# A change to a kernel

A Trainium2 kernel in Tile. Each change is traced through the code before it is run; then its result is given, and at the end why.

## The inputs

From the reference program:

~~~python
D_MODEL = 1024
BATCH = 1
SEQ = 1024
DEPTH = 2
DEC_BATCH = 8
DEC_SEQ = 8
PAST_LEN = 8192
PAGE_SIZE = 128
N_MIXERS = 2
N_CONV_LAYERS = (DEPTH + 1) // 2
N_SSM_LAYERS = DEPTH // 2
CONV_WIDTH = 31
GROUP_SIZE = 16
N_GROUPS = D_MODEL // GROUP_SIZE
STATE_DIM = 64
D_FF = int(math.ceil(8 * D_MODEL / 3 / 256)) * 256
EPS = 1e-6
DT_MIN = 1e-3
DT_MAX = 1e-1
kernel_name = "hybrid_conformer_conv_s5_decoder_step"
~~~

The reference program's inputs, by name, type and shape:

~~~text
x_prompt: float32 [1, 1024, 1024]
x_sample: float32 [8, 8, 1024]
cache_conv: float32 [1, 8, 30, 1024]
state_ssm_re: float32 [1, 8, 64, 64]
state_ssm_im: float32 [1, 8, 64, 64]
norm_mix: float32 [2, 1024]
norm_ffn: float32 [2, 1024]
norm_final: float32 [1024]
conv_w_pw1: float32 [1, 1024, 2048]
conv_b_pw1: float32 [1, 2048]
conv_w_dw: float32 [1, 31, 1024]
conv_b_dw: float32 [1, 1024]
conv_ln_g: float32 [1, 1024]
conv_ln_b: float32 [1, 1024]
conv_w_pw2: float32 [1, 1024, 1024]
ssm_lam_re: float32 [1, 64, 64]
ssm_lam_im: float32 [1, 64, 64]
ssm_log_dt: float32 [1, 64]
ssm_b_re: float32 [1, 64, 64, 16]
ssm_b_im: float32 [1, 64, 64, 16]
ssm_c_re: float32 [1, 64, 16, 64]
ssm_c_im: float32 [1, 64, 16, 64]
ssm_d: float32 [1, 1024]
ssm_w_glu: float32 [1, 1024, 2048]
ssm_b_glu: float32 [1, 2048]
ffn_w_gate: float32 [2, 1024, 2816]
ffn_w_up: float32 [2, 1024, 2816]
ffn_w_down: float32 [2, 2816, 1024]
~~~

## The kernel

This version passes the check below. Parts that the changes do not touch are left out, as marked.

~~~python
import math
from contextlib import ExitStack, contextmanager
import concourse.bass as bass
import concourse.tile as tile
from concourse import mybir
from concourse._compat import with_exitstack
F32 = mybir.dt.float32
F32R = mybir.dt.float32r
I32 = mybir.dt.int32
AF = mybir.ActivationFunctionType
ALU = mybir.AluOpType
P = 128
D = 1024
NFB = D // P
SEQ = 1024
NB, NS = 8, 8
L = 8
NCK = SEQ // L
NCOL = NB + NCK
NT = L * NCOL
DFF = 2816
NFF = DFF // P
W = 31
HIST = W - 1
WIN = HIST + NS
NM = 5
PADC = NM - 1
LAG = 2
G, C, PS = 64, 16, 64
GF = P // C
GU = GF // 2
NU = G // GU
NLV = 7
EPS = 1e-6
TB = 102
CH = ((0, 408), (408, 408), (816, 272))
K_GM0, K_GF0, K_GM1, K_GF1, K_GFIN = 0, 8, 16, 24, 32
K_B1V, K_B1G, K_BDW, K_LNG, K_LNB, K_BGV, K_BGG = 40, 48, 56, 64, 72, 80, 88
K_TAP = 96
K_DREP = K_TAP + NFB * W
K_GREP = K_DREP + G
K_MC = K_GREP + G
K_MJ = K_MC + C
K_SIG = K_MJ + L
K_KR, K_KI = K_SIG + 1, K_SIG + 2
K_ID = K_SIG + 4
K_RJ = K_ID + P
NK = K_RJ + P + L
@with_exitstack
def decoder_kernel(ctx: ExitStack, tc: tile.TileContext, A):
    nc = tc.nc
    V, S, PE, GP, SP = nc.vector, nc.scalar, nc.tensor, nc.gpsimd, nc.sync
    cpool = ctx.enter_context(tc.tile_pool(name="cpool", bufs=1))
    spool = ctx.enter_context(tc.tile_pool(name="spool", bufs=2))
    wpool = ctx.enter_context(tc.tile_pool(name="wpool", bufs=3))
    bpool = ctx.enter_context(tc.tile_pool(name="bpool", bufs=32))
    psum = ctx.enter_context(tc.tile_pool(name="psum", bufs=6, space=bass.MemoryType.PSUM))
    paux = ctx.enter_context(tc.tile_pool(name="paux", bufs=2, space=bass.MemoryType.PSUM))
    dram = ctx.enter_context(tc.tile_pool(name="dram", bufs=1, space=bass.MemoryType.DRAM))
    cst = cpool.tile([P, NK], F32, name="cst")
    ident = cst[:, K_ID : K_ID + P]
    ones = cpool.tile([P, P], F32, name="ones")
    GP.memset(ones, 1.0)
    def big(name, dt=F32):
        return bpool.tile([P, NT], dt, tag="big", name=name)
    def claim(t):
        GP.memset(t[:, :1], 0.0)
    @contextmanager
    def later(n):
        at = tc.cur_priority
        tc.cur_priority = at + n
        yield
        tc.cur_priority = at
    def col(k, i=0):
        return cst[:, k + i : k + i + 1]
    def mm_bank(name):
        return psum.tile([P, 512], F32, tag="mm", name=name)
    def aux_bank(name):
        return paux.tile([P, 512], F32, tag="aux", name=name)
    def banks(name):
        return [mm_bank(f"{name}_{i}") for i in range(3)]
    def fetch_weight(src, name):
        w = wpool.tile([P, D], F32, tag="w", name=name, bufs=2)
        SP.dma_start(w, src)
        return w, name
    def split_weight(w, name):
        wh = wpool.tile([P, D], F32R, tag="wh", name=f"{name}h")
        S.activation(wh, w, AF.Copy)
        wl = wpool.tile([P, D], F32R, tag="wl", name=f"{name}l")
        V.tensor_sub(wl, w, wh.bitcast(F32))
        return wh, wl
    def load_weight(src, name):
        return split_weight(*fetch_weight(src, name))
    def product(ps, w, wcols, x, first, last, chunks=range(len(CH))):
        wh, wl = w[0][:, wcols], w[1][:, wcols]
        for i, (a, b) in enumerate(((wh, x[0]), (wh, x[1]), (wl, x[0]))):
            for c in chunks:
                o, n = CH[c]
                PE.matmul(ps[c][:, :n], a, b[:, o : o + n], start=first and i == 0, stop=last and i == 2)
    def kcols(k):
        return slice(k * P, (k + 1) * P)
    def split_scaled(x, gain, name):
        h = big(f"{name}h", F32R)
        S.activation(h, x, AF.Copy, scale=gain)
        lo = big(f"{name}l", F32R)
        V.scalar_tensor_tensor(lo, x, gain, h.bitcast(F32), op0=ALU.mult, op1=ALU.subtract)
        return h, lo
    def split(x, name):
        h = big(f"{name}h", F32R)
        S.activation(h, x, AF.Copy)
        lo = big(f"{name}l", F32R)
        V.tensor_sub(lo, x, h.bitcast(F32))
        return h, lo
    def blocks_of(o, n):
        return [(b, min(TB, o + n - b)) for b in range(o, o + n, TB)]
    def feature_sum(accs, o, n, scale, add, name):
        bl = blocks_of(o, n)
        ps = aux_bank(f"{name}ps")
        for c, (b, m) in enumerate(bl):
            for i, acc in enumerate(accs):
                PE.matmul(
                    ps[:m, c : c + 1], acc[:, b : b + m], ones[:, 0:1], start=i == 0, stop=i == len(accs) - 1
                )
        s = spool.tile([TB, len(bl)], F32, tag="st", name=f"{name}s", bufs=6)
        m = bl[-1][1]
        nf = len(bl) if m == TB else len(bl) - 1
        if m < TB:
            GP.memset(s, 1.0)
            V.tensor_scalar(s[:m, nf:], ps[:m, nf : nf + 1], scale, add, op0=ALU.mult, op1=ALU.add)
        V.tensor_scalar(s[:, :nf], ps[:TB, :nf], scale, add, op0=ALU.mult, op1=ALU.add)
        return s
    def inv_sqrt(s, name):
        sh = list(s.shape)
        q, t = [spool.tile(sh, F32, tag="st", name=f"{name}{i}", bufs=6) for i in "qt"]
        V.tensor_scalar(q.bitcast(I32), s.bitcast(I32), -0.5, float(0x5F3759DF), op0=ALU.mult, op1=ALU.add)
        for _ in range(3):
            V.tensor_mul(t, q, s)
            V.scalar_tensor_tensor(t, t, -0.5, q, op0=ALU.mult, op1=ALU.mult)
            V.scalar_tensor_tensor(q, t, 1.5, q, op0=ALU.add, op1=ALU.mult)
        return q
    def diagonal(q, o, n, name, pool=None):
        if pool is None:
            dg = big(f"{name}dg")
        else:
            dg = pool.tile([P, CH[0][1]], F32, tag="dg", name=f"{name}dg", bufs=2)
        bl = blocks_of(o, n)
        nf = len(bl) if bl[-1][1] == TB else len(bl) - 1
        V.tensor_mul(
            dg[:TB, : nf * TB].rearrange("p (c t) -> p c t", t=TB),
            ident[:TB, :TB].unsqueeze(1).to_broadcast([TB, nf, TB]),
            q[:, :nf].unsqueeze(2).to_broadcast([TB, nf, TB]),
        )
        if nf < len(bl):
            m = bl[-1][1]
            V.tensor_mul(dg[:TB, nf * TB : n], ident[:TB, :m], q[:, nf : nf + 1].to_broadcast([TB, m]))
        return dg
    def spread(q, out, o, n, name, pool=None, at=0):
        dg = diagonal(q, o, n, name, pool)
        for i, (co, cn) in enumerate(CH):
            if o <= co < o + n:
                ps = aux_bank(f"{name}p{i}")
                PE.matmul(ps[:, :cn], ones[:TB], dg[:TB, co - o : co - o + cn], start=True, stop=True)
                S.activation(out[:, co - at : co - at + cn], ps[:, :cn], AF.Copy)
    def spread_steps(q, ps, o, n, name):
        dg = diagonal(q, o, n, name)
        for j in range(o // NCOL, (o + n) // NCOL):
            PE.matmul(
                ps[:, :NCOL],
                cst[:TB, K_RJ + L - j : K_RJ + L - j + P],
                dg[:TB, j * NCOL - o : (j + 1) * NCOL - o],
                start=j == 0,
                stop=j == L - 1,
            )
    class SquareSum:
        def __init__(self, name, engines=(V,), piece=big):
            self.name, self.engines, self.piece, self.out, self.k = name, engines, piece, None, 0
            self.acc = [None] * len(engines)
        def add(self, x, fb, o=0, n=NT):
            c = slice(o, o + n)
            e = fb % len(self.engines)
            if self.acc[e] is None:
                self.acc[e] = big(f"{self.name}acc{e}")
            if fb == e:
                S.activation(self.acc[e][:, c], x[:, c], AF.Square)
            else:
                self.k += 1
                t = self.piece(f"{self.name}sq{self.k}")
                S.activation(t[:, :n], x[:, c], AF.Square)
                self.engines[e].tensor_add(self.acc[e][:, c], self.acc[e][:, c], t[:, :n])
        def inv(self, o, n):
            nm = f"{self.name}_{o}"
            return inv_sqrt(feature_sum(self.acc, o, n, 1.0 / D, EPS, nm), nm)
        def rstd(self, o=0, n=NT):
            if self.out is None:
                self.out = big(f"{self.name}b")
            spread(self.inv(o, n), self.out, o, n, f"{self.name}_{o}")
            return self.out
    xt = []
    SP.dma_start(cst, A["cst"])
    first_w = []
    for fb in range(NFB):
        t = big(f"x{fb}")
        SP.dma_start(t, A["xT"][fb * P : (fb + 1) * P])
        xt.append(t)
        if fb < 2:
            first_w.append(fetch_weight(A["pw1"][fb * NFB], f"p{'vg'[fb]}0"))
    xn = []
    for fb in range(NFB):
        xn.append(split_scaled(xt[fb], col(K_GM0, fb), f"c{fb}"))
        if fb < 2:
            first_w[fb] = split_weight(*first_w[fb])
    ss = SquareSum("r0")
    for fb in range(NFB):
        ss.add(xt[fb], fb)
    rs = ss.rstd()
    ssm = {}
    def ssm_parameters():
        cp = [P, G]
        n = [0]
        scratch = [[big(f"scr{i}"), 0] for i in range(3)]
        e, et = big("epow"), big("epowT")
        for t in [t for t, _ in scratch] + [e, et]:
            claim(t)
        def small(keep=False, w=1):
            if keep:
                n[0] += 1
                return cpool.tile(cp, F32, name=f"sk{n[0]}")
            place = next(p for p in scratch if p[1] + w <= NT // G)
            t, o = place
            place[1] = o + w
            return t[:, o * G : (o + w) * G]
# ... lines 232 to 258 left out
        V.tensor_scalar(q, q, magic, None, op0=ALU.subtract)
# ... lines 260 to 266 left out
        V.tensor_scalar(r, r, -pi, pi, op0=ALU.max, op1=ALU.min)
        m8 = small(True)
        V.tensor_mul(m8, mag, mag)
        V.tensor_mul(m8, m8, m8)
# ... lines 271 to 273 left out
        V.tensor_scalar(fh, fh, 768.0, None, op0=ALU.subtract)
# ... lines 275 to 277 left out
        zc = cpool.tile([P, NLV, G], F32, name="zc")
        zs = cpool.tile([P, NLV, G], F32, name="zs")
# ... lines 280 to 283 left out
        V.tensor_scalar(tq, tr, magic, None, op0=ALU.add)
        V.tensor_scalar(tq, tq, magic, None, op0=ALU.subtract)
# ... lines 286 to 289 left out
        V.tensor_scalar(tq, tr, magic, None, op0=ALU.add)
        V.tensor_scalar(tq, tq, magic, None, op0=ALU.subtract)
# ... lines 292 to 294 left out
        for y, x in ((tq, tr), (a, r)):
            V.tensor_scalar(y, x, -1.0, None, op0=ALU.mult)
            V.tensor_tensor(y, y, x, op=ALU.max)
            V.tensor_scalar(y, y, -1.0, math.pi / 2, op0=ALU.mult, op1=ALU.add)
        den, inv, t1 = small(), small(), small()
        V.tensor_mul(den, lr, lr)
        V.tensor_mul(t1, li, li)
        V.tensor_add(den, den, t1)
        V.reciprocal(inv, den)
        sn, cs = small(), small()
        S.activation(sn, r, AF.Sin)
        S.activation(cs, a, AF.Sin)
        S.activation(zsf, tr, AF.Sin)
        S.activation(zcf, tq, AF.Sin)
        V.tensor_scalar(zsf, zsf, col(K_SIG), None, op0=ALU.mult)
        ar, ai = small(), small()
        V.tensor_mul(ar, mag, cs)
        V.tensor_mul(ai, mag, sn)
        nr, cfr, cfi, t2 = small(), small(), small(), small()
        V.tensor_scalar(nr, ar, 1.0, None, op0=ALU.subtract)
        V.tensor_mul(den, den, inv)
        V.tensor_scalar(den, den, -1.0, 2.0, op0=ALU.mult, op1=ALU.add)
        V.tensor_mul(den, den, inv)
        V.tensor_mul(cfr, nr, lr)
        V.tensor_mul(t1, ai, li)
# ... lines 320 to 324 left out
        V.tensor_mul(cfi, cfi, den)
        kcr, kci = small(True), small(True)
        V.tensor_scalar(t1, cfi, col(K_KI), None, op0=ALU.mult)
        V.scalar_tensor_tensor(kcr, cfr, col(K_KR), t1, op0=ALU.mult, op1=ALU.add)
        V.tensor_scalar(t1, cfr, col(K_KI), None, op0=ALU.mult)
        V.scalar_tensor_tensor(kci, cfi, col(K_KR), t1, op0=ALU.mult, op1=ALU.subtract)
        def cmul(outr, outi, xr, xi):
            V.tensor_mul(t1, xr, ar)
            V.tensor_mul(t2, xi, ai)
            V.tensor_sub(outr, t1, t2)
            V.tensor_mul(t1, xr, ai)
            V.tensor_mul(t2, xi, ar)
            V.tensor_add(outi, t1, t2)
        Ar = cpool.tile([P, G, L + 1], F32, name="Ar")
        Ai = cpool.tile([P, G, L + 1], F32, name="Ai")
        V.tensor_copy(Ar[:, :, 0], col(K_KR).to_broadcast(cp))
        V.tensor_copy(Ai[:, :, 0], col(K_KI).to_broadcast(cp))
        for t in range(L):
            cmul(Ar[:, :, t + 1], Ai[:, :, t + 1], Ar[:, :, t], Ai[:, :, t])
        p8, q8 = small(True), small(True)
        V.tensor_copy(p8[:PS], Ar[:PS, :, L])
        V.tensor_copy(p8[PS:], Ai[PS:, :, L])
# ... lines 347 to 353 left out
        ed = dram.tile([2, C, L, G, P], F32, name="edup")
        ssm.update(Ar=Ar, Ai=Ai, m8=m8, zc=zc, zs=zs, kcr=kcr, kci=kci, p8=p8, q8=q8, e=e, et=et, ed=ed)
        for nm in ("v1", "w1", "tt", "tc", "ts"):
            ssm[nm] = [dram.tile([P, D], F32, name=f"st_{nm}{fb}") for fb in range(NFB)]
    def transpose_powers():
        e, et = ssm["e"], ssm["et"]
        for b in range(2):
            ps = aux_bank(f"et{b}")
            for j in range(4):
                jj = b * 4 + j
                PE.transpose(ps[:, j * P : (j + 1) * P], e[:, jj * P : (jj + 1) * P], ident)
            S.activation(et[:, b * 512 : (b + 1) * 512], ps, AF.Copy)
    def replicate_powers(c0, n):
        et, ed = ssm["et"], ssm["ed"]
        for c in range(c0, c0 + n):
            for r in range(2):
                SP.dma_start(
                    ed[r, c].rearrange("j g h -> g j h"),
                    et[r * G : (r + 1) * G, : L * P].rearrange("g (j h) -> g j h", h=P),
                )
    def ssm_tables(pool, u):
        fb, half = u // 2, u % 2
# ... lines 376 to 378 left out
        def buf():
            n[0] += 1
            return pool.tile([P, 576], F32, tag="b", name=f"b{u}_{n[0]}")
        def keep(t, kind):
            SP.dma_start(ssm[kind][fb][:, half * 512 : (half + 1) * 512], t[:, :512])
# ... lines 384 to 397 left out
        bc = pool.tile([P, 5, GU, C], F32, tag="bc", name=f"bc{u}", bufs=2)
# ... lines 399 to 406 left out
        w1 = buf()
        S.activation(w1[:, :512].rearrange("p (g c t) -> p g c t", c=C, t=L), wev[:, :, :, 1:], AF.Copy)
        keep(w1, "w1")
        x0, x1 = [pool.tile([P, GU, C], F32, tag="x0", name=f"x{u}_{i}", bufs=4) for i in range(2)]
# ... lines 411 to 416 left out
        S.activation(
            xr[:, :512].rearrange("p (g c j) -> p g c j", c=C, j=L),
            x0.unsqueeze(3).to_broadcast([P, GU, C, L]),
            AF.Copy,
        )
        ps = aux_bank(f"kr{u}")
        for g in range(GU):
            PE.matmul(ps[:, g * P : (g + 1) * P], xr[:, g * P : (g + 1) * P], wev[:, g, :, :L], start=True, stop=True)
        dd = pool.tile([P, GU, C], F32, tag="x0", name=f"dd{u}", bufs=4)
        V.tensor_mul(
# ... lines 427 to 434 left out
        tv = tt[:, :512].rearrange("p (gc i) -> p gc i", i=L)
        V.tensor_scalar(tv, kv, col(K_MJ, 0), None, op0=ALU.mult)
        for s in range(1, L):
            V.scalar_tensor_tensor(
                tv[:, :, s:], kv[:, :, : L - s], col(K_MJ, s), tv[:, :, s:], op0=ALU.mult, op1=ALU.add
            )
        keep(tt, "tt")
# ... lines 442 to 464 left out
    with tc.tile_pool(name="conv", bufs=2) as cv:
        def pointwise(fb):
            if fb == 0:
                wv, wg = first_w
            else:
                wv = load_weight(A["pw1"][fb], f"pv{fb}")
                wg = load_weight(A["pw1"][NFB + fb], f"pg{fb}")
            pv, pg = banks(f"pv{fb}"), banks(f"pg{fb}")
            if fb == 0:
                for k in range(NFB):
                    product(pv, wv, kcols(k), xn[k], k == 0, k == NFB - 1)
                    product(pg, wg, kcols(k), xn[k], k == 0, k == NFB - 1)
            else:
                for p, w in ((pv, wv), (pg, wg)):
                    for k in range(NFB):
                        product(p, w, kcols(k), xn[k], k == 0, k == NFB - 1)
            v, sg = big(f"v{fb}"), big(f"sg{fb}")
            for p, (o, n) in zip(pv, CH):
                V.tensor_mul(v[:, o : o + n], p[:, :n], rs[:, o : o + n])
            for p, (o, n) in zip(pg, CH):
                V.tensor_mul(sg[:, o : o + n], p[:, :n], rs[:, o : o + n])
            S.activation(sg, sg, AF.Sigmoid, bias=col(K_B1G, fb))
            V.scalar_tensor_tensor(v, v, col(K_B1V, fb), sg, op0=ALU.add, op1=ALU.mult)
            return v
        def toeplitz(wr, fb, q):
            shp = [P, 2 * NM, C, L]
            t = cv.tile(shp, F32, tag="tz", name=f"tz{fb}_{q}", bufs=3)
            (V if fb >= NFB - 2 and q % 2 else GP).tensor_mul(
                t,
                wr[:, q * 2 * NM : (q + 1) * 2 * NM].unsqueeze(2).to_broadcast(shp),
                cst[:, K_MC : K_MC + C].unsqueeze(1).unsqueeze(3).to_broadcast(shp),
            )
            return t
        def relayout(fb, v):
            f0 = slice(fb * P, (fb + 1) * P)
            vj = v.rearrange("p (j n) -> p j n", n=NCOL)
            vs = dram.tile([P, L, NCK], F32, name=f"vs{fb}")
            SP.dma_start(vs, vj[:, :, NB:])
            u = big(f"u{fb}")
            uv = u[:, : GF * (PADC + NCK)].rearrange("p (g n) -> p g n", g=GF)
            GP.memset(uv[:, :, :PADC], 0.0)
            SP.dma_start(uv[:, :, PADC:], vs.rearrange("(g c) j n -> (c j) g n", g=GF))
            tail = cv.tile([P, L, 4], F32, tag="tail", name=f"tail{fb}")
            V.tensor_copy(tail, vj[:, :, NCOL - 4 :])
            SP.dma_start(A["vtail"][f0], tail)
            win = cv.tile([P, NB, WIN], F32, tag="win", name=f"win{fb}")
            SP.dma_start(win, A["cache"][f0])
            V.tensor_copy(win[:, :, HIST:].rearrange("p b j -> p j b"), vj[:, :, :NB])
            SP.dma_start(A["vwin"][f0], win)
            y = big(f"y{fb}")
            ysm = y.rearrange("p (j n) -> p j n", n=NCOL)[:, :, :NB].rearrange("p j b -> p b j")
            V.tensor_scalar(ysm, win[:, :, 0:NS], col(K_TAP, fb * W), None, op0=ALU.mult)
            for k in range(1, W):
                V.scalar_tensor_tensor(
                    ysm, win[:, :, k : k + NS], col(K_TAP, fb * W + k), ysm, op0=ALU.mult, op1=ALU.add
                )
            wr = cv.tile([P, GF * NM, L], F32, tag="wr", name=f"wr{fb}")
            SP.dma_start(wr, A["wrep"][fb])
            return uv, wr, y
        def depthwise(fb, uv, wr, y):
            yu = big(f"yu{fb}")
            yuv = yu[:, : GF * NCK].rearrange("p (g n) -> p g n", g=GF)
            ys = dram.tile([P, L, NCK], F32, name=f"ys{fb}")
            for h in range(2):
                ps = aux_bank(f"dw{fb}_{h}")
                for g in range(GU):
                    if g % 2 == 0:
                        tz = toeplitz(wr, fb, h * 2 + g // 2)
                    for m in range(NM):
                        PE.matmul(
                            ps[:, g * P : (g + 1) * P],
                            tz[:, (g % 2) * NM + m].rearrange("p c i -> p (c i)"),
                            uv[:, h * GU + g, PADC - m : PADC - m + NCK],
                            start=m == 0,
                            stop=m == NM - 1,
                        )
                S.activation(yu[:, h * 512 : (h + 1) * 512], ps, AF.Copy)
                hp = slice(h * PS, (h + 1) * PS)
                SP.dma_start(
# ... lines 544 to 546 left out
        def moments(fb):
            bias = col(K_BDW, fb)
            if fb < NFB // 2:
                if fb == 0:
                    ln["s"] = big("lnsum")
                    V.tensor_scalar(ln["s"], yt[0], bias, None, op0=ALU.add)
                else:
                    V.scalar_tensor_tensor(ln["s"], yt[fb], bias, ln["s"], op0=ALU.add, op1=ALU.add)
                if fb < NFB // 2 - 1:
                    return
                ln["c"], ln["q"] = big("lnc"), big("lnsq")
                spread(feature_sum([ln["s"]], 0, NT, 2.0 / D, 0.0, "lc"), ln["c"], 0, NT, "lc")
                V.scalar_tensor_tensor(ln["s"], ln["c"], -float(NFB // 2), ln["s"], op0=ALU.mult, op1=ALU.add)
                for k in range(fb + 1):
# ... lines 561 to 566 left out
        def deviations(fb):
            V.scalar_tensor_tensor(yt[fb], yt[fb], col(K_BDW, fb), ln["c"], op0=ALU.add, op1=ALU.subtract)
            if fb == 0:
                S.activation(ln["q"], yt[fb], AF.Square)
            else:
                t = big(f"lnd{fb}")
                S.activation(t, yt[fb], AF.Square)
                V.tensor_add(ln["q"], ln["q"], t)
        staged, ln = [], {}
        silu = spool.tile([P, 1], F32, tag="silu", name="silu", bufs=1)
        GP.memset(silu, 0.0)
        for fb in range(NFB + LAG):
            if fb < NFB:
# ... lines 580 to 586 left out
    with tc.tile_pool(name="lnp", bufs=2) as lp:
        def chunk_tile(tag, name, bufs=2):
            return lp.tile([P, CH[0][1]], F32, tag=tag, name=name, bufs=bufs)
        scales = []
        for o, n in CH:
            y = yt[NFB - 1]
            c = slice(o, o + n)
            V.scalar_tensor_tensor(
                y[:, c], y[:, c], col(K_BDW, NFB - 1), ln["c"][:, c], op0=ALU.add, op1=ALU.subtract
            )
            V.tensor_add(ln["s"][:, c], ln["s"][:, c], y[:, c])
# ... lines 598 to 600 left out
            bl = blocks_of(o, n)
            ps = aux_bank(f"ln{o}")
            nb = len(bl)
            for i, x in enumerate((ln["s"], ln["q"])):
                for k, (b, m) in enumerate(bl):
                    at = i * nb + k
                    PE.matmul(ps[:m, at : at + 1], x[:, b : b + m], ones[:, 0:1], start=True, stop=True)
            var, sm = [lp.tile([TB, nb], F32, tag="ls", name=f"ls{o}_{i}", bufs=4) for i in range(2)]
            m = bl[-1][1]
            parts = [(TB, 0, nb)]
            if m < TB:
                GP.memset(var, 1.0)
                GP.memset(sm, 1.0)
                parts = [(TB, 0, nb - 1), (m, nb - 1, nb)]
            for m, c0, c1 in parts:
                V.tensor_scalar(sm[:m, c0:c1], ps[:m, c0:c1], 1.0 / D, None, op0=ALU.mult)
                V.tensor_scalar(var[:m, c0:c1], ps[:m, nb + c0 : nb + c1], 1.0 / D, EPS, op0=ALU.mult, op1=ALU.add)
            sq = lp.tile([TB, nb], F32, tag="lm", name=f"lm{o}", bufs=2)
            V.tensor_mul(sq, sm, sm)
# ... lines 620 to 623 left out
            for nm, t in (("r", q), ("m", sm)):
                out = chunk_tile(f"ln{nm}", f"ln{nm}{o}", 3)
                spread(t, out, o, n, f"l{nm}{o}", lp, o)
                pair.append(out)
            scales.append(pair)
        yn = [(big(f"n{fb}h", F32R), big(f"n{fb}l", F32R)) for fb in range(NFB)]
        for (o, n), (lr, lm) in zip(CH, scales):
            c = slice(o, o + n)
            for fb in range(NFB):
                y = yt[fb][:, c]
                V.tensor_mul(y, y, lr[:, :n])
                V.tensor_sub(y, y, lm[:, :n])
                S.activation(y, y, AF.Silu, bias=col(K_LNB, fb), scale=col(K_LNG, fb))
                h, lo = yn[fb]
                S.activation(h[:, c], y, AF.Copy)
                V.tensor_sub(lo[:, c], y, h[:, c].bitcast(F32))
    xt = []
    ahead = 3
    p2w = [load_weight(A["pw2"][fb], f"pw2_{fb}") for fb in range(ahead)]
    p2p = [[None] * len(CH) for _ in range(ahead)]
    for ci in range(len(CH)):
        for fb in range(ahead):
            p2p[fb][ci] = mm_bank(f"p2_{fb}_{ci}")
        for k in range(NFB):
            for fb in range(ahead):
                product(p2p[fb], p2w[fb], kcols(k), yn[k], k == 0, k == NFB - 1, (ci,))
        if ci == 0:
            for fb in range(NFB):
                xt.append(big(f"xr{fb}"))
                SP.dma_start(xt[fb], A["xT"][fb * P : (fb + 1) * P])
        for fb in range(ahead):
            o, n = CH[ci]
            V.tensor_add(xt[fb][:, o : o + n], xt[fb][:, o : o + n], p2p[fb][ci][:, :n])
    for fb in range(ahead, NFB):
        t = xt[fb]
        w = load_weight(A["pw2"][fb], f"pw2_{fb}")
        ps = banks(f"p2_{fb}")
        for k in range(NFB):
            product(ps, w, kcols(k), yn[k], k == 0, k == NFB - 1)
        for p, (o, n) in zip(ps, CH):
            V.tensor_add(t[:, o : o + n], t[:, o : o + n], p[:, :n])
        if fb == ahead:
            with later(1000):
                ssm_parameters()
    def ffn(layer, gain, name, piece, on_chunk, on_block=None, extra=None, before_last=None):
        ss = SquareSum(name)
        xn = []
        for fb in range(NFB):
            xn.append(split_scaled(xt[fb], col(gain, fb), f"{name}x{fb}"))
            ss.add(xt[fb], fb)
        rs = ss.rstd()
        mids = {}
        def half(kind, f, p):
            w = load_weight(A[kind][layer, f], f"{name}{kind}{f}")
            for k in range(NFB):
                product(p, w, kcols(k), xn[k], k == 0, k == NFB - 1)
        def scaled(p, f, kind):
            t = big(f"{name}{kind}t{f}")
            for q, (o, n) in zip(p, CH):
                V.tensor_mul(t[:, o : o + n], q[:, :n], rs[:, o : o + n])
            return t
        def gate(f):
            p = banks(f"{name}g{f}")
            half("gate", f, p)
            t = scaled(p, f, "g")
            S.activation(t, t, AF.Silu)
            return t
        def up(f, s):
            p = banks(f"{name}u{f}")
            half("up", f, p)
            t = scaled(p, f, "u")
            V.tensor_mul(t, t, s)
            mids[f] = split(t, f"{name}m{f}")
        def down(fs):
            ws = {f: load_weight(A["down"][layer, f], f"{name}d{f}") for f in fs}
            for fb in range(NFB):
                p = banks(f"{name}d{fs[0]}_{fb}")
                for f in fs:
                    product(p, ws[f], kcols(fb), mids[f], f == fs[0], f == fs[-1])
                for q, (o, n) in zip(p, CH):
                    V.tensor_add(xt[fb][:, o : o + n], xt[fb][:, o : o + n], q[:, :n])
        for f in range(NFF):
            s = gate(f)
            if f >= 2 and f % 2 == 0:
                down((f - 2, f - 1))
            up(f, s)
            if extra is not None:
                extra(f)
        if before_last is not None:
            before_last()
        fs = (NFF - 2, NFF - 1)
        ws = {f: load_weight(A["down"][layer, f], f"{name}d{f}") for f in fs}
        ss = SquareSum(f"{name}n", (GP, V), piece)
        for o, n in CH:
            for fb in range(NFB):
                p = mm_bank(f"{name}e{o}_{fb}")
                for f in fs:
                    (wh, wl), (mh, ml) = ws[f], mids[f]
                    for i, (a, b) in enumerate(((wh, mh), (wh, ml), (wl, mh))):
                        PE.matmul(
                            p[:, :n],
                            a[:, kcols(fb)],
                            b[:, o : o + n],
                            start=f == fs[0] and i == 0,
                            stop=f == fs[1] and i == 2,
                        )
                V.tensor_add(xt[fb][:, o : o + n], xt[fb][:, o : o + n], p[:, :n])
                if on_block is not None:
                    on_block(fb, o, n)
                ss.add(xt[fb], fb, o, n)
            on_chunk(ss, o, n)
    with tc.tile_pool(name="tab", bufs=8) as tab:
        def tables(f):
            if f == 0:
                transpose_powers()
            if 1 <= f <= 4:
                replicate_powers((f - 1) * 4, 4)
            if 5 <= f < 5 + NU:
                ssm_tables(tab, f - 5)
        def piece(name):
            return tab.tile([P, 576], F32, tag="b", name=name)
        stash = {}
        def load_stash(fb):
            stash[fb] = {}
            for nm in ("v1", "w1", "tt", "tc", "ts"):
                if fb >= 3 and nm in ("tc", "ts"):
                    t = wpool.tile([P, D], F32, tag="wh" if nm == "tc" else "wl", name=f"ld_{nm}{fb}")
                else:
                    t = big(f"ld_{nm}{fb}")
                SP.dma_start(t[:, :D], ssm[nm][fb])
                stash[fb][nm] = t
        hs = [dram.tile([P, L, NCOL], F32, name=f"hs{fb}") for fb in range(NFB)]
        rsu = cpool.tile([P, NCOL], F32, name="rsu")
        step_ps = []
        def store_x(fb, o, n):
            js = slice(o // NCOL, (o + n) // NCOL)
            SP.dma_start(hs[fb][:, js], xt[fb][:, o : o + n].rearrange("p (j n) -> p j n", n=NCOL))
        def step_scales(ss, o, n):
            q = ss.inv(o, n)
            if o == 0:
                step_ps.append(aux_bank("steps"))
            spread_steps(q, step_ps[0], o, n, f"steps{o}")
            if o + n == NT:
                V.tensor_copy(rsu, step_ps[0][:, :NCOL])
        def stash_head():
            load_stash(0)
        ffn(0, K_GF0, "f0", piece, step_scales, store_x, extra=tables, before_last=stash_head)
    yn = []
    su = {}
    def load_u(fb):
        su[fb] = big(f"su{fb}").rearrange("p (g n) -> p g n", g=GF)
        SP.dma_start(su[fb], hs[fb].rearrange("(g c) j n -> (c j) g n", g=GF))
    with tc.tile_pool(name="ssm", bufs=6) as sm:
        s0 = sm.tile([P, G, NB], F32, tag="s0", name="s0", bufs=1)
        SP.dma_start(s0, A["s0"])
        pend = sm.tile([P, G, NB], F32, tag="pend", name="pend", bufs=1)
        fc = sm.tile([P, G], F32, tag="fc", name="fc", bufs=1)
        fs = sm.tile([P, G], F32, tag="fs", name="fs", bufs=1)
        def swapped(fb):
            V.tensor_mul(su[fb], su[fb], rsu.unsqueeze(1).to_broadcast([P, GF, NCOL]))
            st = stash[fb]
            v1 = st["v1"][:, :D].rearrange("p (g h q) -> p g h q", h=2, q=PS)
            v1s = big(f"v1s{fb}")
            v1x = v1s[:, :D].rearrange("p (g h q) -> p g h q", h=2, q=PS)
            w1 = st["w1"]
            w1s = big(f"w1s{fb}")
            for i in range(2):
                S.activation(v1x[:, :, i], v1[:, :, 1 - i], AF.Copy)
                S.activation(w1s[i * PS : (i + 1) * PS, :D], w1[(1 - i) * PS : (2 - i) * PS, :D], AF.Copy)
            st.update(v1v=v1, v1x=v1x, w1s=w1s)
        def state_space(fb):
            st = stash[fb]
            uv, v1, v1x, w1, w1s = su[fb], st["v1v"], st["v1x"], st["w1"], st["w1s"]
            yu = big(f"syu{fb}")
            for hf in range(2):
                g0 = fb * GF + hf * GU
                gs = slice(g0, g0 + GU)
# ... lines 801 to 803 left out
                rot, rt, cw = [sm.tile([P, 576], F32, tag="r", name=f"r{fb}_{hf}_{i}") for i in range(3)]
# ... lines 805 to 808 left out
                swv = sw[:, : GU * (NCOL + 1)].rearrange("p (g n) -> p g n", g=GU)
                pst = aux_bank(f"pq{fb}_{hf}")
                for pr in range(2):
                    p1 = mm_bank(f"p1_{fb}_{hf}_{pr}")
                    p1v = p1[:, : 2 * NCOL].rearrange("p (g n) -> p g n", g=2)
                    for i in range(2):
                        gl = hf * GU + pr * 2 + i
                        PE.matmul(
                            p1v[:, i], v1[:, gl].rearrange("p h q -> p (h q)"), uv[:, gl], start=True, stop=True
                        )
                        k = pr * 2 + i
                        PE.matmul(
                            pst[:, k * NCK : (k + 1) * NCK],
                            v1x[:, gl].rearrange("p h q -> p (h q)"),
                            uv[:, gl, NB:],
                            start=True,
                            stop=True,
                        )
                    q = slice(pr * 2, pr * 2 + 2)
                    V.tensor_mul(rotv[:, q], p1v[:, :, NB:], cosv[:, q])
                    S.activation(pend[:, g0 + pr * 2 : g0 + pr * 2 + 2], p1v[:, :, :NB], AF.Copy)
                V.tensor_mul(rt[:, :512], pst, st["ts"][:, o : o + 512])
                V.tensor_add(rot[:, :512], rot[:, :512], rt[:, :512])
                for k in range(GU):
# ... lines 833 to 839 left out
                    )
                S.activation(cwv[:, :, :NB], s0[:, gs], AF.Copy)
                GP.memset(cwv[:, :, NB : NB + 1], 0.0)
                GP.memset(swv[:, :, : NB + 1], 0.0)
                V.tensor_mul(cwv[:, :, NB + 1 :], rtv, cosv)
                V.tensor_mul(swv[:, :, NB + 1 :], rtv, sinv)
                GP.tensor_copy(fc[:, gs], cwv[:, :, NCOL])
                GP.tensor_copy(fs[:, gs], swv[:, :, NCOL])
                for pr in range(2):
                    py = mm_bank(f"py{fb}_{hf}_{pr}")
                    pyv = py[:, : 2 * NCOL].rearrange("p (g n) -> p g n", g=2)
                    for i in range(2):
                        k = pr * 2 + i
                        gl = hf * GU + k
                        gc = slice(gl * P, (gl + 1) * P)
                        PE.matmul(pyv[:, i], st["tt"][:, gc], uv[:, gl], start=True, stop=False)
                        PE.matmul(pyv[:, i], w1[:, gc], cwv[:, k, :NCOL], start=False, stop=False)
                        PE.matmul(pyv[:, i], w1s[:, gc], swv[:, k, :NCOL], start=False, stop=True)
                    gl = hf * GU + pr * 2
                    S.activation(yu[:, gl * NCOL : (gl + 2) * NCOL], py[:, : 2 * NCOL], AF.Gelu_apprx_tanh)
            ys = dram.tile([P, L, NCOL], F32, name=f"gs{fb}")
# ... lines 861 to 866 left out
        for fb in range(1, 3):
            load_u(fb)
            load_stash(fb)
        for fb in range(NFB):
# ... lines 871 to 876 left out
        fx = sm.tile([P, G], F32, tag="fx", name="fx", bufs=1)
# ... lines 878 to 881 left out
        s0x = sm.tile([P, G, NB], F32, tag="s0x", name="s0x", bufs=1)
        SP.dma_start(s0x, A["s0x"])
        shp = [P, G, NB]
        V.tensor_mul(s0, s0, ssm["p8"].unsqueeze(2).to_broadcast(shp))
        V.tensor_mul(s0x, s0x, ssm["q8"].unsqueeze(2).to_broadcast(shp))
        V.tensor_add(s0, s0, s0x)
        V.tensor_add(s0, s0, pend)
        SP.dma_start(A["sts"], s0)
    xt = []
    for fb in range(NFB):
        t = big(f"xg{fb}")
        SP.dma_start(t, hs[fb].rearrange("p j n -> p (j n)"))
        xt.append(t)
        wv = load_weight(A["glu"][fb], f"gv{fb}")
        wg = load_weight(A["glu"][NFB + fb], f"gg{fb}")
        pv, pg = banks(f"gv{fb}"), banks(f"gg{fb}")
        if fb == 0:
            for k in range(NFB):
                product(pg, wg, kcols(k), yn[k], k == 0, k == NFB - 1)
                product(pv, wv, kcols(k), yn[k], k == 0, k == NFB - 1)
        else:
            for p, w in ((pg, wg), (pv, wv)):
                for k in range(NFB):
                    product(p, w, kcols(k), yn[k], k == 0, k == NFB - 1)
        sg = big(f"gs_{fb}")
        for p, (o, n) in zip(pg, CH):
            S.activation(sg[:, o : o + n], p[:, :n], AF.Sigmoid, bias=col(K_BGG, fb))
        for p, (o, n) in zip(pv, CH):
            V.scalar_tensor_tensor(
                sg[:, o : o + n], p[:, :n], col(K_BGV, fb), sg[:, o : o + n], op0=ALU.add, op1=ALU.mult
            )
        V.tensor_add(xt[fb], xt[fb], sg)
    def finish(ss, o, n):
        rs = ss.rstd(o, n)
        for fb in range(NFB):
            y = fin.tile([P, CH[0][1]], F32, tag="o", name=f"o{fb}_{o}")
            V.scalar_tensor_tensor(
                y[:, :n], xt[fb][:, o : o + n], col(K_GFIN, fb), rs[:, o : o + n], op0=ALU.mult, op1=ALU.mult
            )
            SP.dma_start(A["yT"][fb * P : (fb + 1) * P, o : o + n], y[:, :n])
    with tc.tile_pool(name="fin", bufs=8) as fin:
        def piece(name):
            return fin.tile([P, CH[0][1]], F32, tag="sq", name=name, bufs=4)
        ffn(1, K_GF1, "f1", piece, finish)
_OUT = {
    "yT": (D, NT),
    "vtail": (D, L, 4),
    "vwin": (D, NB, WIN),
    "stp": (P, G),
    "sts": (P, G, NB),
}
def _layout(i):
    import numpy as np
    f32 = np.float32
    a = {}
    xp = i["x_prompt"][0].reshape(NCK, L, D).transpose(2, 1, 0)
    xs = i["x_sample"].transpose(2, 1, 0)
    a["xT"] = np.concatenate([xs, xp], axis=2).reshape(D, NT)
    def blocks(w):
        k, n = w.shape
        return w.reshape(k // P, P, n // P, P).transpose(2, 1, 0, 3).reshape(n // P, P, k)
    a["pw1"] = blocks(i["conv_w_pw1"][0])
    a["pw2"] = blocks(i["conv_w_pw2"][0])
    a["glu"] = blocks(i["ssm_w_glu"][0])
    a["gate"] = np.stack([blocks(w) for w in i["ffn_w_gate"]])
    a["up"] = np.stack([blocks(w) for w in i["ffn_w_up"]])
    a["down"] = i["ffn_w_down"].reshape(2, NFF, P, D)
    def feat(v):
        return v.reshape(-1, P).T
    wdw = i["conv_w_dw"][0]
    cst = np.zeros((P, NK), f32)
    for k, v in (
        (K_GM0, i["norm_mix"][0]),
        (K_GM1, i["norm_mix"][1]),
        (K_GF0, i["norm_ffn"][0]),
        (K_GF1, i["norm_ffn"][1]),
        (K_GFIN, i["norm_final"]),
        (K_B1V, i["conv_b_pw1"][0]),
        (K_BDW, i["conv_b_dw"][0]),
# ... lines 961 to 967 left out
    def per_channel(v):
        return np.repeat(v.reshape(G, C).T, L, axis=0)
# ... lines 970 to 987 left out
    def states(v):
        return np.concatenate([v.T, v.T], axis=0)
# ... lines 990 to 992 left out
    c = np.stack([i["ssm_c_re"][0], i["ssm_c_im"][0]]).transpose(0, 1, 3, 2)
    gain = np.broadcast_to(i["norm_mix"][1].reshape(1, G, 1, C), (1, G, PS, C))
    bc = np.concatenate([b, c, gain]).reshape(5, NU, GU, PS, C).transpose(1, 3, 0, 2, 4)
    a["sBC"] = np.concatenate([bc, bc], axis=1)
    bv = b.reshape(2, NU, GU, PS, C).transpose(1, 4, 0, 2, 3)
# ... lines 998 to 1002 left out
def _unlayout(r, cache):
    import numpy as np
    y = r["yT"].reshape(D, L, NCOL)
    y_sample = y[:, :, :NB].transpose(2, 1, 0)
    y_prompt = y[:, :, NB:].transpose(2, 1, 0).reshape(1, SEQ, D)
    tail = r["vtail"].transpose(2, 1, 0).reshape(4 * L, D)[4 * L - HIST :]
    win = r["vwin"].transpose(1, 2, 0)[:, NS:]
    stp = r["stp"].reshape(2, PS, G).transpose(0, 2, 1)
    sts = r["sts"].reshape(2, PS, G, NB).transpose(0, 3, 2, 1)
    out = (y_prompt, y_sample, tail[None, None], win[None], stp[0][None, None], stp[1][None, None], sts[0][None], sts[1][None])
    return tuple(np.ascontiguousarray(o) for o in out)
def kernel(**inputs):
    import numpy as _np
    import concourse.bacc as _bacc
    import concourse.tile as _tile
    from concourse import mybir as _mybir
    from concourse.bass_utils import run_bass_kernel_spmd as _run
    arrays = _layout({k: _np.asarray(v) for k, v in inputs.items()})
    nc = _bacc.Bacc("TRN2", target_bir_lowering=False, num_devices=1)
    aps = {}
    for k, v in arrays.items():
        aps[k] = nc.dram_tensor(f"in_{k}", v.shape, _mybir.dt.from_np(v.dtype), kind="ExternalInput").ap()
    for k, shape in _OUT.items():
        aps[k] = nc.dram_tensor(f"out_{k}", shape, F32, kind="ExternalOutput").ap()
    with _tile.TileContext(nc) as tc:
        decoder_kernel(tc, aps)
    r = _run(nc, [{f"in_{k}": v for k, v in arrays.items()}], core_ids=[0])
# ... lines 1030 to 1032 left out
~~~

## The check

Each version is built for the chip and then run in the instruction-level simulator with its race detector on. The run must end, and the outputs must be finite and agree with the reference within bounds. A version can fail by a data race, a semaphore race, a deadlock, NaN or inf, wrong values, a read of memory that it has not written, or a refusal by the build. The simulator fills memory that was never written with NaN and refuses most reads of bytes that still belong to an earlier tile. Tile gives a tile its slot at its first write; tiles of one tag take their slots in the order in which the code first writes them, while other ready work may be reordered; a deadlock over slots is found when the kernel is built. The race detector takes semaphore waits and drains, with what follows from them, as order. Queue order serves between TensorE's matmuls and transposes, except in the row-tile case below; on another engine it does not order a compute instruction's write after an earlier compute instruction's read, whatever the distance. It also counts as data races, when nothing orders them, two engines on one PSUM bank and 32-partition quadrant, reads included; two matmuls from different row tiles of one tiling mode into one bank and quadrant; and two Pool instructions in which different Q7 cores both read or both write the same 16 partitions, the cores being counted from each operand's start partition. A wait on an engine's compute instruction covers its earlier compute instructions. Most reads of SBUF or PSUM bytes last written under another tensor's name are refused, padding included.

## Change 1, to the kernel above

~~~diff
--- before.py
+++ after.py
@@ -172,28 +172,28 @@
                 stop=j == L - 1,
             )
     class SquareSum:
-        def __init__(self, name, engines=(V,), piece=big):
-            self.name, self.engines, self.piece, self.out, self.k = name, engines, piece, None, 0
-            self.acc = [None] * len(engines)
+        def __init__(self, name, pool_blocks=(), piece=big):
+            self.name, self.piece, self.out, self.k = name, piece, None, 0
+            self.groups = [b for b in (pool_blocks, [f for f in range(NFB) if f not in pool_blocks]) if b]
+            self.acc = [None] * len(self.groups)
         def add(self, x, fb, o=0, n=NT):
             c = slice(o, o + n)
-            e = fb % len(self.engines)
+            e = 0 if fb in self.groups[0] else 1
             if self.acc[e] is None:
                 self.acc[e] = big(f"{self.name}acc{e}")
-            if fb == e:
+            if fb == self.groups[e][0]:
                 S.activation(self.acc[e][:, c], x[:, c], AF.Square)
             else:
                 self.k += 1
                 t = self.piece(f"{self.name}sq{self.k}")
                 S.activation(t[:, :n], x[:, c], AF.Square)
-                self.engines[e].tensor_add(self.acc[e][:, c], self.acc[e][:, c], t[:, :n])
+                (GP if e < len(self.groups) - 1 else V).tensor_add(self.acc[e][:, c], self.acc[e][:, c], t[:, :n])
         def inv(self, o, n):
             nm = f"{self.name}_{o}"
             return inv_sqrt(feature_sum(self.acc, o, n, 1.0 / D, EPS, nm), nm)
-        def rstd(self, o=0, n=NT):
-            if self.out is None:
-                self.out = big(f"{self.name}b")
-            spread(self.inv(o, n), self.out, o, n, f"{self.name}_{o}")
+        def rstd(self):
+            self.out = big(f"{self.name}b")
+            spread(self.inv(0, NT), self.out, 0, NT, self.name)
             return self.out
     xt = []
     SP.dma_start(cst, A["cst"])
@@ -665,7 +665,7 @@
         if fb == ahead:
             with later(1000):
                 ssm_parameters()
-    def ffn(layer, gain, name, piece, on_chunk, on_block=None, extra=None, before_last=None):
+    def ffn(layer, gain, name, piece, pool_blocks, on_chunk, on_block=None, extra=None, before_last=None):
         ss = SquareSum(name)
         xn = []
         for fb in range(NFB):
@@ -713,7 +713,8 @@
             before_last()
         fs = (NFF - 2, NFF - 1)
         ws = {f: load_weight(A["down"][layer, f], f"{name}d{f}") for f in fs}
-        ss = SquareSum(f"{name}n", (GP, V), piece)
+        ss = SquareSum(f"{name}n", pool_blocks, piece)
+        after = None
         for o, n in CH:
             for fb in range(NFB):
                 p = mm_bank(f"{name}e{o}_{fb}")
@@ -731,7 +732,11 @@
                 if on_block is not None:
                     on_block(fb, o, n)
                 ss.add(xt[fb], fb, o, n)
-            on_chunk(ss, o, n)
+                if after is not None and fb >= 2:
+                    next(after, None)
+            after = on_chunk(ss, o, n)
+        for _ in after:
+            pass
     with tc.tile_pool(name="tab", bufs=8) as tab:
         def tables(f):
             if f == 0:
@@ -760,6 +765,8 @@
             SP.dma_start(hs[fb][:, js], xt[fb][:, o : o + n].rearrange("p (j n) -> p j n", n=NCOL))
         def step_scales(ss, o, n):
             q = ss.inv(o, n)
+            yield
+            yield
             if o == 0:
                 step_ps.append(aux_bank("steps"))
             spread_steps(q, step_ps[0], o, n, f"steps{o}")
@@ -767,7 +774,7 @@
                 V.tensor_copy(rsu, step_ps[0][:, :NCOL])
         def stash_head():
             load_stash(0)
-        ffn(0, K_GF0, "f0", piece, step_scales, store_x, extra=tables, before_last=stash_head)
+        ffn(0, K_GF0, "f0", piece, (0, 2, 4, 6), step_scales, store_x, extra=tables, before_last=stash_head)
     yn = []
     su = {}
     def load_u(fb):
@@ -912,17 +919,35 @@
             )
         V.tensor_add(xt[fb], xt[fb], sg)
     def finish(ss, o, n):
-        rs = ss.rstd(o, n)
-        for fb in range(NFB):
-            y = fin.tile([P, CH[0][1]], F32, tag="o", name=f"o{fb}_{o}")
-            V.scalar_tensor_tensor(
-                y[:, :n], xt[fb][:, o : o + n], col(K_GFIN, fb), rs[:, o : o + n], op0=ALU.mult, op1=ALU.mult
-            )
-            SP.dma_start(A["yT"][fb * P : (fb + 1) * P, o : o + n], y[:, :n])
-    with tc.tile_pool(name="fin", bufs=8) as fin:
+        q = ss.inv(o, n)
+        yield
+        yield
+        dg = diagonal(q, o, n, f"fin{o}", fin)
+        ps = aux_bank(f"fin{o}")
+        PE.matmul(ps[:, :n], ones[:TB], dg[:TB, :n], start=True, stop=True)
+        rs = ps
+        if o + n < NT:
+            rs = fin.tile([P, CH[0][1]], F32, tag="rs", name=f"fin{o}r", bufs=2)
+            S.activation(rs[:, :n], ps[:, :n], AF.Copy)
+        yield
+        for pr in range(NFB // 2):
+            y = fin.tile([P, 2, CH[0][1]], F32, tag="o", name=f"o{pr}_{o}", bufs=4)
+            for i in range(2):
+                fb = pr * 2 + i
+                if o + n < NT:
+                    S.activation(y[:, i, :n], xt[fb][:, o : o + n], AF.Copy, scale=col(K_GFIN, fb))
+                    GP.tensor_mul(y[:, i, :n], y[:, i, :n], rs[:, :n])
+                else:
+                    V.scalar_tensor_tensor(
+                        y[:, i, :n], xt[fb][:, o : o + n], col(K_GFIN, fb), rs[:, :n], op0=ALU.mult, op1=ALU.mult
+                    )
+            out = A["yT"][pr * 2 * P : (pr + 1) * 2 * P, o : o + n].rearrange("(f p) n -> p f n", p=P)
+            SP.dma_start(out, y[:, :, :n])
+            yield
+    with tc.tile_pool(name="fin", bufs=2) as fin:
         def piece(name):
             return fin.tile([P, CH[0][1]], F32, tag="sq", name=name, bufs=4)
-        ffn(1, K_GF1, "f1", piece, finish)
+        ffn(1, K_GF1, "f1", piece, (0, 1), finish)
 _OUT = {
     "yT": (D, NT),
     "vtail": (D, L, 4),
~~~

### Trace

**Step 1. The hunks.**
- `SquareSum.__init__/add`: `groups` replaces `engines`; picks the accumulator `e`, the first block, and GP or V for the add. The accumulators have tag "big".
- `rstd`: loses its arguments, always spreads 0..NT.
- `ffn`: new argument `pool_blocks`; `on_chunk` becomes a generator, advanced by `next(after, None)` for `fb >= 2` of the following chunk, then drained.
- `step_scales`: two yields; touches tags "st", "aux", "big".
- First `ffn` call: `(0, 2, 4, 6)`.
- `finish`: generator; new tags "dg", "rs" (bufs 2), "o" now `[P, 2, 408]` bufs 4; one aux bank per chunk; S and GP scaling; paired output DMA.
- Pool `fin` bufs 8 to 2; second call `(0, 1)`.

**Step 2. Groups.** Default `()`: the empty tuple is filtered, `groups = [[0..7]]`, `e = 0`, first block 0, and `0 < 0` is false, so V adds. For `(0, 2, 4, 6)`: groups are the evens and `[1, 3, 5, 7]`; firsts 0 and 1; GP adds for e=0, V for e=1. For `(0, 1)`: acc0 is written by fb 0, GP adds fb 1; acc1 is written by fb 2 (`fb == self.groups[e][0]`), V adds 3..7. Each chunk's columns get a `Square` write before any add, and all eight blocks are summed once. `feature_sum` reads both accumulators with start on i=0 and stop on i=1, consecutively per column.

**Step 3. `rstd()` callers.** Two remain, both `rs = ss.rstd()` without arguments. The tile names inside change from `r0_0` to `r0` in `spread`, giving `r0dg`, `r0p0`; `inv` keeps `r0_0ps`. No clash with `r0b` or `r0acc0`.

**Step 4. Generator schedule.** A generator body does not run at the call. Chunk 0 (o=0): `after` is None. Chunk 1 (o=408): six `next` calls, fb 2..7, on chunk 0's generator. Is six enough, since `after` is then overwritten?
- `step_scales`: call 1 runs `inv`, call 2 is empty, call 3 runs `spread_steps` and ends; `None` absorbs StopIteration.
- `finish`: call 1 `inv`; call 2 empty; call 3 (fb 4) diagonal, matmul, `rs`; call 4 (fb 5) runs pr 0 up to its `yield`; call 5 (fb 6) pr 1; call 6 (fb 7) pr 2.

`range(NFB // 2)` has four trips, and the `yield` follows each DMA. pr 3 needs call 7. After fb 7 comes `after = on_chunk(ss, o, n)`, which drops the old generator with pr 3 unrun. The same happens to chunk 1's generator during chunk 2. Only the last generator is drained by `for _ in after: pass`, so chunk 2 runs pr 0..3.

**Step 5. What the dropped trip would write.** pr 3 has `out = A["yT"][768:1024, o : o + n]`. For o=0 and o=408 this DMA is never traced. So `yT[768:1024, 0:816]` has no writer; the removed loop over `fb` was the only other store to `yT`. Written: rows 0..767 for all 1088 columns, rows 768..1023 for columns 816..1087. `_unlayout` reshapes all of `r["yT"]` to `(D, L, NCOL)`, NCOL = 136, so steps j = 0..5 of features 768..1023 enter both `y_sample` and `y_prompt`. The simulator fills never-written memory with NaN. No instruction reads `yT`, so the read check has nothing to refuse; the NaN shows in the outputs. The end of `kernel` (lines 1030 to 1032) is left out.

**Step 6. Does anything fail earlier: aux slots in layer 0?** `paux` has 2 slots. Order: `f0n_0ps` (freed after its V reads), `steps` (held from j=0 to the `rsu` copy), `f0n_408ps`, `f0n_816ps`. One slot held, one cycling; each `ps` is released by `tensor_scalar` reads that need only earlier work. `steps` accumulates j=0..2, 3..5, 6..7 with start at j=0; the other start flags fall in other banks, since live tiles do not share a bank. The Trainium skill, page "PSUM — Partial Sum Buffer", says such a flag clears only the bank that holds the output. `o == 0` runs first, so `step_ps[0]` exists for o=408. `rsu` is written in the drain, before `swapped` reads it.

**Step 7. Aux, "st", "dg", "rs", "o" in layer 1.** Aux order: `f1n_0ps`, `fin0`, `f1n_408ps`, `fin408`, `f1n_816ps`, `fin816`. The first two `fin` banks are freed by the S copy; the last is read by eight V instructions and nothing follows it. "st" (6 slots): s, q, t per chunk; q of chunk 0 dies at `diagonal`, before chunk 1's `inv`. "dg" and "rs": 2 slots, 3 and 2 tiles. "o": 3+3+4 = 10 tiles over 4 slots, each freed by its own DMA. No tile waits on a later-traced one, so no slot cycle forms.

**Step 8. "big" pressure from the delay.** In layer 0 `dg = big(...)` is short-lived, taken at fb 4 of the next chunk. Live: xt 8, accumulators 2, mids 4, stash 5, leftovers `e`/`et` already read; far below 32 once `xn` is released after the last `up`.

**Step 9. Coverage of `dg` and `rs`.** n=408: four blocks of 102, nf=4, columns 0..407 written on 102 partitions. n=272: blocks 102, 102, 68; nf=2 writes 0..203, the tail writes `dg[:TB, 204:272]`; `s` was memset to 1.0, so rows 68..101 of q are finite. The matmul reads `dg[:TB, :n]` and writes `ps[:, :n]`, at most 408 ≤ 512 columns. `rs[:, :n]` and `y[:, i, :n]` are written before they are read, and the DMA reads only `y[:, :, :n]`.

**Step 10. Legality.** `GP.tensor_mul` runs only under `o + n < NT`, where `rs` is the SBUF copy; the same page forbids GpSimd any PSUM operand, and the condition keeps `ps` away from it. In the last chunk V has one PSUM input, and V is its only reader. `AF.Copy` with a `[P, 1]` fp32 scale reads SBUF and writes SBUF. All GP operands start at partition 0, so each Q7 core keeps its own 16 partitions across neighbouring Pool instructions. The DMA's SBUF side has partitions on dim 0 and runs of 1632 bytes; `(f p) n -> p f n` sends `y[:, i]` to rows of fb = 2pr+i. S-to-GP-to-DMA dependencies on `y` are plain tile accesses that Tile orders with semaphores.

**Step 11. Space of `fin`, per partition.** Before: "o" 8×1632 + "sq" 4×1632 = 19,584 B. After: "o" 4×3264 = 13,056, "sq" 6,528, "dg" 3,264, "rs" 3,264 = 26,112 B. `tab`, in the same place beside the permanent pools, holds "b" 8×2304 = 18,432 plus "bc" 2×1280 and "x0" 4×256 = 22,016. Permanent: big 32×4352 = 139,264; wpool 8×4096 = 32,768; `cst` 754 columns ≈ 3,016; ones 512; Ar, Ai 4,608; zc, zs 3,584; rsu 544; about six kept tiles 1,536; spool about 400: roughly 186,300. With `fin`: about 212,400 B, against about 208 KiB = 212,992 usable by the Trainium skill's page "SBUF — State Buffer". The margin is some 600 bytes, and kept tiles in the left-out part of `ssm_parameters` are not countable. `conv` holds tz 3×5120 = 15,360, wr 2,560, win 2,432, tail 256 = 20,608, which gives no bound. The printed sum fits; a refusal stays possible.

**Step 12. Forecast.** The missing seventh `next` is certain on every schedule: `yT[768:1024, 0:816]` is never stored and should come out as NaN. A space refusal would come earlier but is only possible, the sum landing just under the limit. No race or deadlock was found. The expected failure is NaN in the outputs.

Verdict before the run: it produces NaN or inf (chance of passing: 2 in 100).

### Result

The version produced NaN or inf.

~~~text
output 0 (1, 1024, 1024): relative error nan (under 2e-2 is asked for); farthest at (0, 0, 768): nan for -2.495178699493408; 196608 of 1048576 elements are not finite
output 1 (8, 8, 1024): relative error nan (under 2e-2 is asked for); farthest at (0, 0, 768): nan for -3.858654499053955; 12288 of 65536 elements are not finite
output 2 (1, 1, 30, 1024): relative error 5.236e-07 (under 2e-2 is asked for); farthest at (0, 0, 27, 373): 1.6212949752807617 for 1.6212979555130005
output 3 (1, 8, 30, 1024): relative error 2.861e-07 (under 2e-2 is asked for); farthest at (0, 5, 23, 439): -1.536213755607605 for -1.5362168550491333
output 4 (1, 1, 64, 64): relative error 1.420e-06 (under 2e-2 is asked for); farthest at (0, 0, 44, 1): -0.03517134487628937 for -0.035171546041965485
output 5 (1, 1, 64, 64): relative error 1.467e-06 (under 2e-2 is asked for); farthest at (0, 0, 36, 2): -0.10390122979879379 for -0.10390143096446991
output 6 (1, 8, 64, 64): relative error 4.682e-07 (under 2e-2 is asked for); farthest at (0, 6, 62, 43): -0.19443760812282562 for -0.19443732500076294
output 7 (1, 8, 64, 64): relative error 4.652e-07 (under 2e-2 is asked for); farthest at (0, 4, 23, 33): 0.15835078060626984 for 0.15835055708885193
~~~

## Trying a fix

Step 4 found it: `after` is overwritten with pr 3 unrun. The 196608 NaN elements are 768 prompt positions by 256 features; the 12288 are 48 sample positions by 256. Each superseded generator must be drained first; an extra `next` would only refit the count.

~~~diff
--- before.py
+++ after.py
@@ -735,4 +735,6 @@
                 if after is not None and fb >= 2:
                     next(after, None)
+            for _ in after or ():
+                pass
             after = on_chunk(ss, o, n)
         for _ in after:
~~~

Every generator now runs to its end, so pr 3 stores `yT[768:1024]` for chunks 0 and 408 as well. In layer 0 the old generator is already finished there, so nothing changes. Tag "o" goes from 10 to 12 tiles over 4 slots, each freed by its own DMA, and no pool grows. The other six outputs already agreed. The remaining risk is a wrong value or race in the newly traced instructions, which repeat the form of pr 0 to 2. Chance of passing: 95 in 100.

The patched version passed the check.

The pass confirms that draining each generator before `after` is reassigned supplies the missing stores; the patched version was not run on a chip. The patch cures the fault and takes nothing of the change back. Pr 3 of the first two chunks is now traced right after pr 2, behind the next chunk's last block. The code shows no other place to mend.

## Why change 1 failed

The rule comes from the code: a generator runs only as far as it is advanced, and replacing the variable that holds it discards the rest without an error. Before the change `finish` was a plain call that stored all eight blocks before it returned, so no count of advances could leave a store out.

A chip would be harmed too: the stores are absent from the program, so those outputs would hold whatever the buffer held (not run).

The trace in hindsight. The forecast was right. Step 4 decided it by counting six advances against seven needed, and the region in step 5 matches both non-finite counts.

Four slips, none decisive. Step 1 says of the generator "then drained"; only the last one was, as step 4 says. Step 8: "taken at fb 4 of the next chunk" holds for the first two chunks; the last chunk's `dg` is taken in the final drain. Step 11: "`cst` 754 columns ≈ 3,016"; `NK` is 628 + 128 + 8 = 764 columns, 3,056 bytes. Step 10: "runs of 1632 bytes" holds for n=408; the last chunk has 272 × 4 = 1088.

Step 11 guessed "about six kept tiles" (five are printed), and step 5 rested on the left-out end of `kernel`. The first result settles both doubts: the build accepted the space, and the NaN reached the outputs. The patched version keeps the same pools.

To carry over. When a callback becomes a generator that a loop advances with `next`, check that the loop makes at least the advances it needs, or that it is drained before its variable is reassigned. Then list who writes every row and column of the output.
